# SBUF placement of the attention working buffers in a hand-synchronised two-block transformer kernel

A Trainium2 kernel in raw Bass, reviewed for correctness before it was run.

## The reference

~~~python
import math
import jax, jax.numpy as jnp
from jax import lax
import numpy as np
D_MODEL = 1024
BATCH = 1
SEQ = 512
DEPTH = 1
HEAD_DIM = 64
D_MIX = D_MODEL
D_ATTN = D_MIX // 2
D_SGU = D_MIX - D_ATTN
N_ATTN_HEADS = D_ATTN // HEAD_DIM
N_SGU_GROUPS = D_SGU // HEAD_DIM
SGU_GROUP_DIM = D_SGU // N_SGU_GROUPS
D_IN_PROJ = 3 * D_ATTN + 2 * D_SGU
DILATED_BRANCHES = ((128, 1), (512, 4), (2048, 16))
SGU_CHUNK = 128
D_FF = 4 * D_MODEL
N_REL_BUCKETS = 32
REL_MAX_DISTANCE = 1024
RMS_EPS = 1e-6
LN_EPS = 1e-5
NEG_INF = -1e30
def rms_norm(x, g):
    xf = x.astype(jnp.float32)
    y = xf * lax.rsqrt(jnp.mean(xf * xf, axis=-1, keepdims=True) + RMS_EPS)
    return (y * g.astype(jnp.float32)).astype(x.dtype)
def layer_norm(x, g, b):
    xf = x.astype(jnp.float32)
    mu = jnp.mean(xf, axis=-1, keepdims=True)
    xc = xf - mu
    y = xc * lax.rsqrt(jnp.mean(xc * xc, axis=-1, keepdims=True) + LN_EPS)
    return (y * g.astype(jnp.float32) + b.astype(jnp.float32)).astype(x.dtype)
def t5_bucket(rel):
    half = N_REL_BUCKETS // 2
    max_exact = half // 2
    ret = jnp.where(rel > 0, half, 0)
    n = jnp.abs(rel)
    nf = jnp.maximum(n, 1).astype(jnp.float32)
    large = max_exact + (jnp.log(nf / max_exact) / math.log(REL_MAX_DISTANCE / max_exact)
                         * (half - max_exact)).astype(jnp.int32)
    large = jnp.minimum(large, half - 1)
    return ret + jnp.where(n < max_exact, n, large)
def dilated_window_branch(q, k, v, rel_bias, window, dil):
    B, S, H, Dh = q.shape
    half = window // (2 * dil)
    blk = half
    L = S // dil
    nb = -(-L // blk)
    Lp = nb * blk
    def to_blocks(t):
        t = t.reshape(B, L, dil, H, Dh).transpose(0, 2, 1, 3, 4)
        t = jnp.pad(t, ((0, 0), (0, 0), (0, Lp - L), (0, 0), (0, 0)))
        return t.reshape(B, dil, nb, blk, H, Dh)
    def neighbourhood(t):
        tp = jnp.pad(t, ((0, 0), (0, 0), (1, 1), (0, 0), (0, 0), (0, 0)))
        return jnp.concatenate([tp[:, :, :-2], tp[:, :, 1:-1], tp[:, :, 2:]], axis=3)
    qb = to_blocks(q)
    kw = neighbourhood(to_blocks(k))
    vw = neighbourhood(to_blocks(v))
    q_local = jnp.arange(blk)
    k_local = jnp.arange(3 * blk) - blk
    rel = k_local[None, :] - q_local[:, None]
    bias = rel_bias[t5_bucket(rel * dil)].astype(jnp.float32)
    k_idx = jnp.arange(nb)[:, None] * blk + k_local[None, :]
    valid = (jnp.abs(rel) <= half)[None] & ((k_idx >= 0) & (k_idx < L))[:, None, :]
    s = jnp.einsum('brnqhd,brnkhd->brnhqk', qb, kw).astype(jnp.float32)
    s = s + bias.transpose(2, 0, 1)
    s = jnp.where(valid[:, None], s, NEG_INF)
    m = jnp.max(s, axis=-1, keepdims=True)
    p = jnp.exp(s - m)
    den = jnp.sum(p, axis=-1, keepdims=True)
    o = jnp.einsum('brnhqk,brnkhd->brnqhd', (p / den).astype(v.dtype), vw)
    lse = (m + jnp.log(den))[..., 0].transpose(0, 1, 2, 4, 3)
    o = o.reshape(B, dil, Lp, H, Dh)[:, :, :L].transpose(0, 2, 1, 3, 4).reshape(B, S, H, Dh)
    lse = lse.reshape(B, dil, Lp, H)[:, :, :L].transpose(0, 2, 1, 3).reshape(B, S, H)
    return o, lse
def dilated_attention(q, k, v, rel_bias):
    outs, lses = [], []
    for window, dil in DILATED_BRANCHES:
        o, l = dilated_window_branch(q, k, v, rel_bias, window, dil)
        outs.append(o)
        lses.append(l)
    w = jax.nn.softmax(jnp.stack(lses, axis=0), axis=0)
    return jnp.einsum('ibsh,ibshd->bshd', w.astype(q.dtype), jnp.stack(outs, axis=0))
def spatial_gating(u, v, ln_g, ln_b, w_s, b_s):
    B, S, _ = u.shape
    nc = S // SGU_CHUNK
    v = layer_norm(v, ln_g, ln_b).reshape(B, nc, SGU_CHUNK, N_SGU_GROUPS, SGU_GROUP_DIM)
    mixed = jnp.einsum('gts,bnsgc->bntgc', w_s, v) + b_s.T[None, None, :, :, None]
    return u * mixed.reshape(B, S, D_SGU)
def hybrid_layer(x, g_pre_mix, w_in, sgu_ln_g, sgu_ln_b, sgu_w, sgu_b, w_out, g_post_mix,
                 g_pre_ffn, w_ff1, w_ff2, g_post_ffn, rel_bias):
    B, S, _ = x.shape
    h = rms_norm(x, g_pre_mix)
    z = h @ w_in
    q, k, v, zu, zv = jnp.split(
        z, [D_ATTN, 2 * D_ATTN, 3 * D_ATTN, 3 * D_ATTN + D_SGU], axis=-1)
    q = q.reshape(B, S, N_ATTN_HEADS, HEAD_DIM) * (HEAD_DIM ** -0.5)
    k = k.reshape(B, S, N_ATTN_HEADS, HEAD_DIM)
    v = v.reshape(B, S, N_ATTN_HEADS, HEAD_DIM)
    attn = dilated_attention(q, k, v, rel_bias).reshape(B, S, D_ATTN)
    sgu = spatial_gating(jax.nn.gelu(zu), jax.nn.gelu(zv), sgu_ln_g, sgu_ln_b, sgu_w, sgu_b)
    mix = jnp.concatenate([attn, sgu], axis=-1) @ w_out
    x = x + rms_norm(mix, g_post_mix)
    h = rms_norm(x, g_pre_ffn)
    f = jnp.square(jax.nn.relu(h @ w_ff1)) @ w_ff2
    return x + rms_norm(f, g_post_ffn)
def first_inputs(seed: int = 0) -> dict:
    key = jax.random.key(seed)
    ks = jax.random.split(key, 16)
    f32 = jnp.float32
    def nrm(k, shape, scale):
        return jax.random.normal(k, shape, f32) * scale
    def gain(k, shape):
        return 1.0 + 0.05 * jax.random.normal(k, shape, f32)
    return {
        "x": jax.random.normal(ks[0], (BATCH, SEQ, D_MODEL), f32),
        "g_pre_mix": gain(ks[1], (DEPTH, D_MODEL)),
        "w_in": nrm(ks[2], (DEPTH, D_MODEL, D_IN_PROJ), D_MODEL ** -0.5),
        "sgu_ln_g": gain(ks[3], (DEPTH, D_SGU)),
        "sgu_ln_b": nrm(ks[4], (DEPTH, D_SGU), 0.02),
        "sgu_w": nrm(ks[5], (DEPTH, N_SGU_GROUPS, SGU_CHUNK, SGU_CHUNK), SGU_CHUNK ** -0.5),
        "sgu_b": gain(ks[6], (DEPTH, N_SGU_GROUPS, SGU_CHUNK)),
        "w_out": nrm(ks[7], (DEPTH, D_MIX, D_MODEL), D_MIX ** -0.5),
        "g_post_mix": gain(ks[8], (DEPTH, D_MODEL)),
        "g_pre_ffn": gain(ks[9], (DEPTH, D_MODEL)),
        "w_ff1": nrm(ks[10], (DEPTH, D_MODEL, D_FF), D_MODEL ** -0.5),
        "w_ff2": nrm(ks[11], (DEPTH, D_FF, D_MODEL), D_FF ** -0.5),
        "g_post_ffn": gain(ks[12], (DEPTH, D_MODEL)),
        "rel_bias": nrm(ks[13], (N_REL_BUCKETS, N_ATTN_HEADS), 0.5),
    }
def first_block(x, g_pre_mix, w_in, sgu_ln_g, sgu_ln_b, sgu_w, sgu_b, w_out, g_post_mix,
              g_pre_ffn, w_ff1, w_ff2, g_post_ffn, rel_bias):
    for layer in range(DEPTH):
        x = hybrid_layer(x, g_pre_mix[layer], w_in[layer], sgu_ln_g[layer], sgu_ln_b[layer],
                         sgu_w[layer], sgu_b[layer], w_out[layer], g_post_mix[layer],
                         g_pre_ffn[layer], w_ff1[layer], w_ff2[layer], g_post_ffn[layer],
                         rel_bias)
    return x
DEPTH_2 = 2
CHUNK = 64
EPS = 1e-6
D_CONV = D_MODEL // 2
N_CONV_GROUPS = 4
CONV_WIDTH = 31
D_POOL = D_MODEL // 2
POOL_WINDOWS = (2, 4, 8, 16)
N_POOL_GROUPS = len(POOL_WINDOWS)
POOL_GROUP = D_POOL // N_POOL_GROUPS
HG_HEADS = 8
HG_DK = D_MODEL // HG_HEADS
HG_DV = HG_DK
D_HG = HG_HEADS * HG_DK
D_FF_2 = -(-8 * D_MODEL // (3 * 256)) * 256
N_EVEN = (DEPTH_2 + 1) // 2
N_ODD = DEPTH_2 // 2
def rmsnorm(x, g):
    xf = x.astype(jnp.float32)
    y = xf * lax.rsqrt(jnp.mean(xf * xf, axis=-1, keepdims=True) + EPS)
    return (y * g.astype(jnp.float32)).astype(x.dtype)
def layernorm(x, g, b):
    xf = x.astype(jnp.float32)
    mu = jnp.mean(xf, axis=-1, keepdims=True)
    var = jnp.mean(jnp.square(xf - mu), axis=-1, keepdims=True)
    y = (xf - mu) * lax.rsqrt(var + EPS)
    return (y * g.astype(jnp.float32) + b.astype(jnp.float32)).astype(x.dtype)
def swiglu_ffn(h, w1, w3, w2):
    return (jax.nn.silu(h @ w1) * (h @ w3)) @ w2
def conv_pool_mixer(h, w_in, dw_w, dw_b, ln_g, ln_b, pool_w, pool_scale, w_out):
    B, T, _ = h.shape
    z = h @ w_in
    a_val = z[..., :D_CONV]
    a_gate = z[..., D_CONV:2 * D_CONV]
    u = z[..., 2 * D_CONV:]
    a = a_val * jax.nn.sigmoid(a_gate)
    a = lax.conv_general_dilated(
        a, dw_w[:, None, :].astype(a.dtype), window_strides=(1,),
        padding=[(CONV_WIDTH - 1, 0)],
        dimension_numbers=('NWC', 'WIO', 'NWC'),
        feature_group_count=D_CONV) + dw_b
    a = jax.nn.silu(layernorm(a, ln_g, ln_b))
    ug = u.reshape(B, T, N_POOL_GROUPS, POOL_GROUP)
    cs = jnp.cumsum(ug.astype(jnp.float32), axis=1)
    cs = jnp.pad(cs, ((0, 0), (1, 0), (0, 0), (0, 0)))
    t = jnp.arange(T)
    means = []
    for g, w in enumerate(POOL_WINDOWS):
        lo = jnp.maximum(t + 1 - w, 0)
        s = cs[:, 1:, g] - cs[:, lo, g]
        cnt = jnp.minimum(t + 1, w).astype(jnp.float32)[:, None]
        means.append(s / cnt)
    pooled = jnp.stack(means, axis=2)
    d = (pooled - ug.astype(jnp.float32)).astype(u.dtype)
    p = jnp.einsum('btgc,gcd->btgd', d, pool_w).reshape(B, T, D_POOL) * pool_scale
    return jnp.concatenate([a, p], axis=-1) @ w_out
def hgrn2_mixer(h, w_in, lb, gn_g, w_out):
    B, T, _ = h.shape
    NC = T // CHUNK
    z = h @ w_in
    q, f_raw, i, g = jnp.split(z, 4, axis=-1)
    f = lb + (1.0 - lb) * jax.nn.sigmoid(f_raw.astype(jnp.float32))
    log_f = jnp.log(f)
    k = 1.0 - f
    def to_chunks(a, dh):
        a = a.astype(jnp.float32).reshape(B, NC, CHUNK, HG_HEADS, dh)
        return a.transpose(1, 0, 3, 2, 4)
    qc = to_chunks(q, HG_DK)
    kc = to_chunks(k, HG_DK)
    vc = to_chunks(i, HG_DV)
    bc = jnp.cumsum(to_chunks(log_f, HG_DK), axis=3)
    tril = jnp.tril(jnp.ones((CHUNK, CHUNK), dtype=bool))
    def step(S, inp):
        qt, kt, vt, bt = inp
        diff = bt[:, :, :, None, :] - bt[:, :, None, :, :]
        decay = jnp.exp(jnp.where(tril[:, :, None], diff, -jnp.inf))
        scores = jnp.einsum('bhtk,bhsk,bhtsk->bhts', qt, kt, decay)
        o = (jnp.einsum('bhts,bhsv->bhtv', scores, vt)
             + jnp.einsum('bhtk,bhkv->bhtv', qt * jnp.exp(bt), S))
        b_last = bt[:, :, -1:, :]
        S = (jnp.exp(b_last[:, :, 0, :])[..., None] * S
             + jnp.einsum('bhsk,bhsv->bhkv', kt * jnp.exp(b_last - bt), vt))
        return S, o
    S0 = jnp.zeros((B, HG_HEADS, HG_DK, HG_DV), jnp.float32)
    _, o = lax.scan(step, S0, (qc, kc, vc, bc))
    o = o.transpose(1, 0, 3, 2, 4).reshape(B, T, HG_HEADS, HG_DV)
    o = o * lax.rsqrt(jnp.mean(o * o, axis=-1, keepdims=True) + EPS)
    o = o * gn_g.astype(jnp.float32).reshape(HG_HEADS, HG_DV)
    o = o.reshape(B, T, D_HG).astype(h.dtype) * jax.nn.silu(g)
    return o @ w_out
def second_inputs(seed: int = 0) -> dict:
    key = jax.random.key(seed)
    ks = jax.random.split(key, 20)
    nrm = lambda k, shape, s: jax.random.normal(k, shape, jnp.float32) * s
    gain = lambda k, shape: 1.0 + 0.05 * jax.random.normal(k, shape, jnp.float32)
    d_in0 = 2 * D_CONV + D_POOL
    return {
        "x": jax.random.normal(ks[0], (BATCH, SEQ, D_MODEL), jnp.float32),
        "norm_mix_g": gain(ks[1], (DEPTH_2, D_MODEL)),
        "norm_ffn_g": gain(ks[2], (DEPTH_2, D_MODEL)),
        "final_g": gain(ks[3], (D_MODEL,)),
        "cp_w_in": nrm(ks[4], (N_EVEN, D_MODEL, d_in0), D_MODEL ** -0.5),
        "cp_dw_w": nrm(ks[5], (N_EVEN, CONV_WIDTH, D_CONV), CONV_WIDTH ** -0.5),
        "cp_dw_b": nrm(ks[6], (N_EVEN, D_CONV), 0.01),
        "cp_ln_g": gain(ks[7], (N_EVEN, D_CONV)),
        "cp_ln_b": nrm(ks[8], (N_EVEN, D_CONV), 0.01),
        "cp_pool_w": nrm(ks[9], (N_EVEN, N_POOL_GROUPS, POOL_GROUP, POOL_GROUP), POOL_GROUP ** -0.5),
        "cp_pool_scale": gain(ks[10], (N_EVEN, D_POOL)),
        "cp_w_out": nrm(ks[11], (N_EVEN, D_CONV + D_POOL, D_MODEL), (D_CONV + D_POOL) ** -0.5),
        "hg_w_in": nrm(ks[12], (N_ODD, D_MODEL, 4 * D_HG), D_MODEL ** -0.5),
        "hg_lb_logits": nrm(ks[13], (DEPTH_2, D_HG), 0.1),
        "hg_gn_g": gain(ks[14], (N_ODD, D_HG)),
        "hg_w_out": nrm(ks[15], (N_ODD, D_HG, D_MODEL), D_HG ** -0.5),
        "ffn_w1": nrm(ks[16], (DEPTH_2, D_MODEL, D_FF_2), D_MODEL ** -0.5),
        "ffn_w3": nrm(ks[17], (DEPTH_2, D_MODEL, D_FF_2), D_MODEL ** -0.5),
        "ffn_w2": nrm(ks[18], (DEPTH_2, D_FF_2, D_MODEL), D_FF_2 ** -0.5),
    }
def second_block(x, norm_mix_g, norm_ffn_g, final_g, cp_w_in, cp_dw_w, cp_dw_b,
              cp_ln_g, cp_ln_b, cp_pool_w, cp_pool_scale, cp_w_out, hg_w_in,
              hg_lb_logits, hg_gn_g, hg_w_out, ffn_w1, ffn_w3, ffn_w2):
    p = jax.nn.softmax(hg_lb_logits.astype(jnp.float32), axis=0)
    lower_bounds = jnp.cumsum(p, axis=0) - p[0:1]
    h = x
    for layer in range(DEPTH_2):
        hn = rmsnorm(h, norm_mix_g[layer])
        j = layer // 2
        if layer % 2 == 0:
            mix = conv_pool_mixer(hn, cp_w_in[j], cp_dw_w[j], cp_dw_b[j], cp_ln_g[j],
                                  cp_ln_b[j], cp_pool_w[j], cp_pool_scale[j], cp_w_out[j])
        else:
            mix = hgrn2_mixer(hn, hg_w_in[j], lower_bounds[layer], hg_gn_g[j], hg_w_out[j])
        h = h + mix
        h = h + swiglu_ffn(rmsnorm(h, norm_ffn_g[layer]), ffn_w1[layer], ffn_w3[layer], ffn_w2[layer])
    return rmsnorm(h, final_g)
def setup_inputs(seed=0):
    out = dict(first_inputs(seed))
    for name, value in second_inputs(seed + 1).items():
        if name != "x":
            out[name + "_2"] = value
    return out
def reference(
    x, g_pre_mix, w_in, sgu_ln_g, sgu_ln_b, sgu_w, sgu_b, w_out, g_post_mix, g_pre_ffn, w_ff1,
    w_ff2, g_post_ffn, rel_bias, norm_mix_g_2, norm_ffn_g_2, final_g_2, cp_w_in_2, cp_dw_w_2,
    cp_dw_b_2, cp_ln_g_2, cp_ln_b_2, cp_pool_w_2, cp_pool_scale_2, cp_w_out_2, hg_w_in_2,
    hg_lb_logits_2, hg_gn_g_2, hg_w_out_2, ffn_w1_2, ffn_w3_2, ffn_w2_2,
):
    x = first_block(
        x, g_pre_mix, w_in, sgu_ln_g, sgu_ln_b, sgu_w, sgu_b, w_out, g_post_mix, g_pre_ffn,
        w_ff1, w_ff2, g_post_ffn, rel_bias,
    )
    return second_block(
        x, norm_mix_g_2, norm_ffn_g_2, final_g_2, cp_w_in_2, cp_dw_w_2, cp_dw_b_2, cp_ln_g_2,
        cp_ln_b_2, cp_pool_w_2, cp_pool_scale_2, cp_w_out_2, hg_w_in_2, hg_lb_logits_2,
        hg_gn_g_2, hg_w_out_2, ffn_w1_2, ffn_w3_2, ffn_w2_2,
    )
_drawn_inputs = setup_inputs
def setup_inputs(seed=0):
    import zlib
    import numpy as np
    out = dict(_drawn_inputs(seed))
    spreads = {}
    factors = {'sgu_ln_b': 4.551,
     'cp_dw_b_2': 8.0,
     'cp_ln_g_2': 3.489,
     'cp_ln_b_2': 8.0,
     'cp_pool_scale_2': 2.801,
     'hg_gn_g_2': 3.664}
    for name, (base, spread) in spreads.items():
        noise = np.random.default_rng([zlib.crc32(name.encode()), seed]).standard_normal(out[name].shape)
        drawn = base * np.exp(spread * noise) if base else spread * noise
        out[name] = __import__('jax').numpy.asarray(drawn.astype(out[name].dtype))
    for name, factor in factors.items():
        out[name] = (out[name] * factor).astype(out[name].dtype)
    return out
~~~

## The kernel before

This version failed with a data race:

~~~text
RaceCondition: Single-core race (core 0)
READ(sgu_vt) without proper synchronization with prior op WRITE(sbias) which is DVE instruction #58, but this READ is only synchronized with DVE instructions through #55.
Prior Instruction I-7769 : DVE TENSOR_TENSOR_REDUCE_ADD_MAX wait:S[filled4]>=7 out=[dt.float32@sbias_set:[[1024, 128], [1, 512]], dt.float32@amax_set:[[8, 128], [1, 1]]] in=[dt.float32@ps_set+2048:[[4096, 128], [1, 512]], dt.float32@btab_set+384:[[7168, 128], [1, 512]], -300000000000000000000000000000000000000, 1] isa_opcode=174 verify=True op_name=TENSOR_TENSOR_REDUCE_ADD_MAX rd1_en=True subdim=0 shape=CustomDveShape.TTSS imm2=0.0 row=1 perf_max=0 stateful=False 
Current Instruction I-2861 :  PE Matmult wait:S[drained6]>=4 out=[dt.float32@ps_set+3072:[[4096, 64], [1, 128]]] in=[dt.float32@wsT_set:[[1024, 128], [1, 128]], dt.float32@sgu_vt_set:[[2048, 128], [1, 64]]] start_tensor_calc=True stop_tensor_calc=True tile_size=(128, 64) tile_position=(0, 0) 
~~~

Parts that the change does not touch are left out, as marked.

~~~python
import math
from contextlib import ExitStack
import numpy as np
import concourse.bass as bass
from concourse import mybir
ALU = mybir.AluOpType
ACT = mybir.ActivationFunctionType
F32 = mybir.dt.float32
F32R = mybir.dt.float32r
I32 = mybir.dt.int32
P = 128
SEQ = 512
D = 1024
KT = D // P
TT = SEQ // P
HEAD_DIM = 64
D_ATTN = D // 2
PAIRS = D_ATTN // P
N_HEADS = D_ATTN // HEAD_DIM
SGU_TILES = (D - D_ATTN) // P
D_FF = 4 * D
D_FF_2 = -(-8 * D // (3 * 256)) * 256
TAPS = 31
PAD = TAPS - 1
POOL_WINDOWS = (2, 4, 8, 16)
POOL_PAD = 16
HG_HEADS = D // P
WIN = 128
LEVELS = [1, 2, 4, 8, 16, 32, 64]
HGOUT_ORDER = ((0, 0), (0, 2), (0, 4), (1, 0), (1, 2), (1, 4), (0, 6), (1, 6))
CPOUT_ORDER = ((0, 4), (0, 6), (1, 4), (1, 6), (0, 0), (0, 2), (1, 0), (1, 2))
N_BUCKETS = 32
REL_MAX = 1024
BRANCHES = ((128, 1), (512, 4), (2048, 16))
SKEW = SEQ + SEQ - P
COPIES = 16
LOG_TABLES = "natural_log_exp_and_others"
RING = 4
COLS = 512
AHEAD = 2
FFN_GROUPS = D_FF // COLS
GLU_GROUPS = D_FF_2 // 256
U_ZV = 0
U_QKV = U_ZV + 4
U_WOUT = U_QKV + 4 * PAIRS
U_FFN = U_WOUT + 8
U_CPIN = U_FFN + 8 * FFN_GROUPS
U_CPOUT = U_CPIN + 12
U_GLU = [U_CPOUT + 8, 0]
U_HGIN = U_GLU[0] + 6 * GLU_GROUPS
U_HGOUT = U_HGIN + 4 * HG_HEADS
U_GLU[1] = U_HGOUT + 8
UNITS = U_GLU[1] + 6 * GLU_GROUPS
VECTORS = (("g_pre_mix", 8), ("g_post_mix", 8), ("g_pre_ffn", 8), ("g_post_ffn", 8),
           ("norm_mix_g_2", 16), ("norm_ffn_g_2", 16), ("final_g_2", 8), ("sgu_ln_g", 4),
           ("sgu_ln_b", 4), ("cp_dw_b_2", 4), ("cp_ln_g_2", 4), ("cp_ln_b_2", 4),
           ("cp_pool_scale_2", 4), ("hg_gn_g_2", 8), ("hg_lb_logits_2", 16))
COL = {}
for _name, _n in VECTORS:
    COL[_name] = sum(n for _, n in VECTORS[:len(COL)])
N_VEC = sum(n for _, n in VECTORS)
class Banks:
    def __init__(self):
        self.count = [0] * 8
        self.first = {}
        self.per = {}
    def stage(self, name, uses, repeats=1):
        n = [0] * 8
        for tag, b in uses:
            n[b] += 1
            self.first[name, tag] = (b, self.count[b] + n[b])
        for tag, b in uses:
            self.per[name, tag] = n[b]
        for b in range(8):
            self.count[b] += n[b] * repeats
    def bank(self, name, tag):
        return self.first[name, tag][0]
    def nth(self, name, tag, turn=0):
        k = self.first[name, tag][1]
        return k if isinstance(turn, int) and turn == 0 else turn * self.per[name, tag] + k
    def before(self, name, tag, turn=0):
        return self.nth(name, tag, turn) - 1
def bank_plan():
    b = Banks()
    up = [(("m", m), m) for m in range(4)]
    b.stage("start", [("vec", 4), ("rel0", 6), ("rel1", 7)] + [(("x", k), k) for k in range(KT)]
            + [("rs", 4), (("tmp", 0), 5), (("tmp", 1), 6)])
    b.stage("zv", up)
    b.stage("small", [("taps", 5), ("ws0", 4), ("ws1", 5)])
    b.stage("zvnorm", [("mean", 4), ("var", 5)])
    b.stage("qkv0", up)
    b.stage("sgu", [(("vt", j), 4 + j) for j in range(4)] + [(("mix", j), 6 + j % 2) for j in range(4)])
    b.stage("qkv", up, PAIRS - 1)
    b.stage("att", [("vtok", 6)] + [(("s", i), 4 + i % 2) for i in range(8)]
            + [(("t", i), 6) for i in range(8)] + [(("o", e), 7) for e in range(2)] + [("oT", 7)], PAIRS)
    out = [(("h", h, m), 4 * h + m) for h in range(2) for m in range(4)]
    b.stage("wout", out)
    b.stage("norm1", [("sum", 0)])
    b.stage("norm2", [("sum", 3)])
    down = [(("d", h, m), 4 + m) for h in range(2) for m in range(4)]
    b.stage("ffn0", [(("m", m), 4 + m) for m in range(4)])
    b.stage("ffnup", up, FFN_GROUPS - 1)
    b.stage("ffndown", down, FFN_GROUPS)
    b.stage("norm3", [("sum", 0)])
    b.stage("norm4", [("sum", 4)])
    b.stage("cpin", [(("g", 0, m), m) for m in range(4)] + [(("g", 2, m), 4 + m) for m in range(4)]
            + [(("g", 1, m), (4, 3, 5, 2)[m]) for m in range(4)] + [(("taps", j), (0, 1, 6)[j]) for j in range(3)]
            + [("odd", 4)] + [(("pool", j), (0, 2, 3, 5)[j]) for j in range(4)]
            + [("mean", 5), ("conv", 7), ("var", 7)])
    b.stage("cpout", out)
    b.stage("norm5", [("sum", 4)])
    b.stage("glu0", up + down, GLU_GROUPS)
    b.stage("norm6", [("sum", 4)])
    b.stage("hgin", up, HG_HEADS)
    b.stage("hg", [("vt", 5), ("own", 7)] + [(("s", i), (4, 5, 7)[i % 3]) for i in range(len(LEVELS))]
            + [("ket", 5), ("u", 6), ("o", 6), ("sum", 4)], HG_HEADS)
    b.stage("hgout", out)
    b.stage("norm7", [("sum", 4)])
    b.stage("glu1", up + down, GLU_GROUPS)
    b.stage("end", [("sum", 7)] + [(("y", t, h), 4 * h + t) for h in range(2) for t in range(TT)])
    return b
def build(nc, x, w, vec, sgu_w, sgu_b, rel_bias, dw_w, pool_w, ident_c, onehot_c, lnmult_c,
          poolinv_c, mask_c, diag_c, scratch, out):
    banks = bank_plan()
    nth, before = banks.nth, banks.before
    with ExitStack() as ctx:
        def sb(name, shape, dt=F32, scope=ctx):
            return scope.enter_context(nc.sbuf_tensor(name, shape, dt))
        def sem(name):
            return ctx.enter_context(nc.semaphore(name))
        raw = sb("raw", [P, RING, 2, COLS])
        whi = sb("whi", [P, RING, 2, COLS], F32R)
        wlo = sb("wlo", [P, RING, 2, COLS], F32R)
        xT = sb("xT", [P, KT, SEQ])
        h_hi = sb("h_hi", [P, KT, SEQ], F32R)
        h_lo = sb("h_lo", [P, KT, SEQ], F32R)
        ident = sb("ident", [P, P])
        ones = sb("ones", [P, P])
        vecs = sb("vecs", [P, N_VEC])
        taps = sb("taps", [P, TAPS, 4])
        eps6 = sb("eps6", [P, 1])
        eps5 = sb("eps5", [P, 1])
        lbt = sb("lbt", [P, 8, HG_HEADS])
        hcol = sb("hcol", [P, HG_HEADS, 4])
        mask = sb("mask", [P, len(LEVELS), 64], I32)
        diag = sb("diag", [P, P], I32)
        poolinv = sb("poolinv", [P, 4, POOL_PAD])
        rs = sb("rs", [P, SEQ])
        sq = sb("sq", [P, 2, SEQ])
        ss = sb("ss", [P, SEQ])
        with ExitStack() as s:
            xin = sb("xin", [P, TT, D], scope=s)
            onehot = sb("onehot", [N_BUCKETS, 1024], scope=s)
            lnmult = sb("lnmult", [N_HEADS, 1024], scope=s)
            relrow = sb("relrow", [N_HEADS, 1024], scope=s)
            wsin = sb("wsin", [P, 8, P], scope=s)
        m_hi = sb("m_hi", [P, KT, SEQ], F32R)
        m_lo = sb("m_lo", [P, KT, SEQ], F32R)
        with ExitStack() as s:
            btab = sb("btab", [P, N_HEADS, SKEW], scope=s)
            with ExitStack() as before_zv:
                vrows = sb("vrows", [N_VEC, P], scope=before_zv)
                trows = sb("trows", [TAPS * 4, P], scope=before_zv)
                relb = sb("relb", [N_BUCKETS, N_HEADS], scope=before_zv)
                xsq = sb("xsq", [P, D], scope=before_zv)
                xss = sb("xss", [P, TT], scope=before_zv)
                xrs = sb("xrs", [P, TT], scope=before_zv)
                xdiag = sb("xdiag", [P, TT, P], scope=before_zv)
            k_lo = sb("k_lo", [P, 2, SEQ], F32R, scope=s)
            vT = sb("vT", [P, SEQ], scope=s)
            ug = sb("ug", [P, SEQ], scope=s)
            with ExitStack() as before_pairs:
                sgu_vt = sb("sgu_vt", [P, TT, SEQ], scope=before_pairs)
                wsT = sb("wsT", [P, 8, P], scope=before_pairs)
            sbias = sb("sbias", [P, 2, SEQ], scope=s)
            prob = sbias
            probT = sb("probT", [P, 2, SEQ], scope=s)
            vtok = sb("vtok", [P, SEQ], scope=s)
            onorm = sb("onorm", [P, TT, P], scope=s)
            q_parts = sb("q_parts", [P, 2, SEQ], F32R, scope=s)
            k_his = sb("k_his", [P, 2, SEQ], F32R, scope=s)
            gsum = ug
            gv = sb("gv", [P, 4, SEQ], scope=s)
            sgub = sb("sgub", [P, 4, P], scope=s)
            amax = sb("amax", [P, 8], scope=s)
            nmax = sb("nmax", [P, 8], scope=s)
            den = sb("den", [P, 8], scope=s)
            rden = sb("rden", [P, 8], scope=s)
        with ExitStack() as s:
            acc = sb("acc", [P, KT, SEQ], scope=s)
            relu = sb("relu", [P, 2, SEQ], scope=s)
            hid = sb("hid", [P, 2, SEQ], scope=s)
        with ExitStack() as s:
            apad = sb("apad", [P, 4, PAD + SEQ], scope=s)
            conv = sb("conv", [P, 4, SEQ], scope=s)
            csig = sb("csig", [P, 2, SEQ], scope=s)
            csum = sb("csum", [P, SEQ], scope=s)
            upad = sb("upad", [P, 4, POOL_PAD + SEQ], scope=s)
            late = sb("late", [P, 8, SEQ], scope=s)
            wsum = sb("wsum", [P, 2, POOL_PAD + SEQ], scope=s)
            pmean = sb("pmean", [P, SEQ], scope=s)
            pdiff = sb("pdiff", [P, 4, SEQ], scope=s)
            poolw = sb("poolw", [P, 4, P], scope=s)
            crs = sb("crs", [P, SEQ], scope=s)
        tapdiag = late[:, :, :].rearrange("p a (b c) -> p (a b) c", c=P)
        csq, pout = late[:, 0:4, :], pdiff
        with ExitStack() as s:
            gate = sb("gate", [P, 2, SEQ], scope=s)
            silu = sb("silu", [P, 2, SEQ], scope=s)
            ghid = sb("ghid", [P, 2, SEQ], scope=s)
        with ExitStack() as s:
            sgf = sb("sgf", [P, SEQ], scope=s)
            sgg = sb("sgg", [P, SEQ], scope=s)
            gT = sb("gT", [P, SEQ], scope=s)
            gs = sb("gs", [P, SEQ], scope=s)
            qh = sb("qh", [P, SEQ], scope=s)
            kk = sb("kk", [P, SEQ], scope=s)
            iT = sb("iT", [P, SEQ], scope=s)
            fT = sb("fT", [P, SEQ], scope=s)
            vh = sb("vh", [P, SEQ], scope=s)
            qd = sb("qd", [P, SEQ], scope=s)
            spans = sb("spans", [P, SEQ], scope=s)
            keT = sb("keT", [P, 3 * P], scope=s)
            state = sb("state", [P, 3 * P], scope=s)
            score = sb("score", [P, SEQ], scope=s)
            hsq = sb("hsq", [P, SEQ], scope=s)
            hln = sb("hln", [P, SEQ], scope=s)
            hrs = hln
            hn = ho = hsq
            fcol = sb("fcol", [P, 4], scope=s)
            gcol = sb("gcol", [P, 1], scope=s)
        with ExitStack() as s:
            yT = sb("yT", [P, KT, SEQ], scope=s)
            otok = sb("otok", [P, TT, D], scope=s)
            yrs = sb("yrs", [P, TT], scope=s)
        ps = ctx.enter_context(nc.psum_tensor("ps", [P, 8, 512], F32))
        def bank(stage, tag):
            return ps[:, banks.bank(stage, tag), :]
        filled = [sem(f"filled{b}") for b in range(8)]
        drained = [sem(f"drained{b}") for b in range(8)]
        x_in = [sem(f"x_in{t}") for t in range(TT)]
        gains_in = sem("gains_in")
        small_in = sem("small_in")
        consts_in = sem("consts_in")
        xss_ready = sem("xss_ready")
        xrs_ready = sem("xrs_ready")
        xdiag_ready = sem("xdiag_ready")
        sgu_in = sem("sgu_in")
        poolw_in = sem("poolw_in")
        rel_out = sem("rel_out")
        btab_in = [sem(f"btab_in{g}") for g in range(2)]
        rel_in = sem("rel_in")
        unit_in = [sem(f"unit_in{i}") for i in range(RING)]
        unit_hi = sem("unit_hi")
        unit_lo = sem("unit_lo")
        unit_begun = sem("unit_begun")
        set_up = sem("set_up")
        lb_step = sem("lb_step")
        lb_exp = sem("lb_exp")
        sq_ready = sem("sq_ready")
        sq_used = sem("sq_used")
        rs_ready = sem("rs_ready")
        hi_ready = sem("hi_ready")
        lo_ready = sem("lo_ready")
        h32_ready = sem("h32_ready")
        h32_lo = sem("h32_lo")
        post_step = sem("post_step")
        x_ready = sem("x_ready")
        gelu_v = sem("gelu_v")
        sgu_step = sem("sgu_step")
        sgu_sq = sem("sgu_sq")
        gsum_step = sem("gsum_step")
        csum_step = sem("csum_step")
        sgu_y = sem("sgu_y")
        ug_ready = sem("ug_ready")
        sg_ready = sem("sg_ready")
        sg_hi = sem("sg_hi")
        sg_lo = sem("sg_lo")
        neg_ready = sem("neg_ready")
        qk_hi = sem("qk_hi")
        qk_lo = sem("qk_lo")
        k_zero = sem("k_zero")
        prob_ready = sem("prob_ready")
        den_inv = sem("den_inv")
        onorm_ready = sem("onorm_ready")
        o_hi = sem("o_hi")
        hid_ready = sem("hid_ready")
        hid_hi = sem("hid_hi")
        hid_lo = sem("hid_lo")
        csig_ready = sem("csig_ready")
        apad_ready = sem("apad_ready")
        tapdiag_ready = sem("tapdiag_ready")
        conv_ready = sem("conv_ready")
        crs_ready = sem("crs_ready")
        tap_done = [sem(f"tap_done{j}") for j in range(3)]
        odd_done = sem("odd_done")
        win_step = sem("win_step")
        pdiff_ready = sem("pdiff_ready")
        pout_ready = sem("pout_ready")
        pout_hi = sem("pout_hi")
        pout_lo = sem("pout_lo")
        cln_step = sem("cln_step")
        cln_sq = sem("cln_sq")
        cln_y = sem("cln_y")
        cs_ready = sem("cs_ready")
        cs_hi = sem("cs_hi")
        cs_lo = sem("cs_lo")
        gate_a = sem("gate_a")
        gate_b = sem("gate_b")
        silu_ready = sem("silu_ready")
        ghid_ready = sem("ghid_ready")
        ghid_hi = sem("ghid_hi")
        ghid_lo = sem("ghid_lo")
        fcol_ready = sem("fcol_ready")
        gcol_ready = sem("gcol_ready")
        sgf_ready = sem("sgf_ready")
        sgg_ready = sem("sgg_ready")
        kk_ready = sem("kk_ready")
        gs_ready = sem("gs_ready")
        fT_ready = sem("fT_ready")
        qd_ready = sem("qd_ready")
        spans_ready = sem("spans_ready")
        grown = sem("grown")
        state_ready = sem("state_ready")
        placing = sem("placing")
        hsq_ready = sem("hsq_ready")
        hln_ready = sem("hln_ready")
        hrs_ready = sem("hrs_ready")
        ho_ready = sem("ho_ready")
        ho_hi = sem("ho_hi")
        ho_lo = sem("ho_lo")
        y_ready = sem("y_ready")
        yrs_ready = sem("yrs_ready")
        out_done = sem("out_done")
        def levels(t, m):
            return t.rearrange("p (n two m) -> p n two m", two=2, m=m)
        def span(i):
            m = LEVELS[i]
            if i == 0:
                return fT[:, :]
            return spans[:, SEQ - 2 * SEQ // m:SEQ - SEQ // m]
        window_span = spans[:, SEQ - 2 * TT:SEQ - TT]
        def own_rows(e):
            return slice(HEAD_DIM * e, HEAD_DIM * (e + 1))
        def tile_of(t, p):
            return t[:, p, :] if isinstance(p, int) else t[:, bass.ds(p, 1), :].squeeze(1)
        block = ctx.enter_context(nc.Block())
        @block.sync
        def _(sp):
            for t in range(TT):
                sp.dma_start(xin[:, t, :], x[t * P:(t + 1) * P, :]).then_inc(x_in[t], 16)
                if t == 0:
                    sp.dma_start(ident[:, :], ident_c).then_inc(gains_in, 16)
                    sp.dma_start(vrows[:, :], vec).then_inc(gains_in, 16)
                    for dst, src in ((relb[:, :], rel_bias), (onehot[:, :], onehot_c), (lnmult[:, :], lnmult_c)):
                        sp.dma_start(dst, src).then_inc(rel_in, 16)
            def load(first, j, halves, turn=0, per=0):
                u = first + j
                if u >= RING:
                    sp.wait_ge(unit_lo, turn * per + (u - RING + 1))
                for a, src in enumerate(halves):
                    dst = raw[:, u % RING, a, :]
                    if len(src.shape) == 3:
                        dst = dst.rearrange("p (b c) -> p b c", b=src.shape[1])
                    sp.dma_start(dst, src).then_inc(unit_in[u % RING], 16)
            def rows(name):
                return w[name].rearrange("(k p) n -> p k n", p=P)
            def pieces(name, kts, c0):
                v = rows(name)
                return [v[:, k, bass.ds(c0, COLS)] for k in kts]
            wi = w["w_in"].rearrange("(k p) (b c) -> p k b c", p=P, c=D_ATTN)
            for j in range(4):
                load(U_ZV, j, [wi[:, 2 * j + a, 4, :] for a in range(2)])
            for i in range(2):
                b = banks.bank("start", f"rel{i}")
                sp.wait_ge(drained[b], nth("start", f"rel{i}"))
# ... lines 377 to 527 left out
        def _(act):
# ... lines 529 to 535 left out
            def square(i, k, tile):
                if k >= 2:
                    act.wait_ge(sq_used, KT * (i - 1) + k - 1)
                act.activation(sq[:, k % 2, :], tile, ACT.Square).then_inc(sq_ready, 1)
            def inv_rms(i):
                b = banks.bank(f"norm{i}", "sum")
# ... lines 542 to 623 left out
            def attend(p, u_count, units, before_it, following=None):
# ... lines 625 to 631 left out
                for i in range(8):
                    act.wait_ge(neg_ready, p * 8 + (i + 1))
                    act.activation(prob[:, i % 2, :], sbias[:, i % 2, :], ACT.Exp, bias=nmax[:, i:i + 1],
                                   accum_out=den[:, i:i + 1]).then_inc(prob_ready, 1)
                    if i % 2:
# ... lines 637 to 853 left out
        def _(pe):
# ... lines 855 to 897 left out
            def norm_sum(i):
                b = banks.bank(f"norm{i}", "sum")
                pe.wait_ge(drained[b], before(f"norm{i}", "sum"))
                if i in (1, 3):
                    pe.wait_ge(sq_used, KT * i - 1)
                    pe.matmul(ps[:, b, :], ones[:, :], ss[:, :], start=True, stop=False)
                    pe.wait_ge(sq_ready, KT * i)
                    pe.matmul(ps[:, b, :], ones[:, :], sq[:, (KT - 1) % 2, :], start=False, stop=True).then_inc(filled[b], 1)
                else:
                    pe.wait_ge(sq_used, KT * i)
# ... lines 908 to 991 left out
            def attend(p, units, before_it, following=None):
                def turn(i):
                    pe.wait_ge(prob_ready, p * 8 + (i + 1))
                    pe.wait_ge(drained[6], before("att", ("t", i), p))
                    for k in range(TT):
                        mm = pe.transpose(ps[:, 6, k * P:(k + 1) * P], prob[:, i % 2, k * P:(k + 1) * P], ident[:, :])
                    mm.then_inc(filled[6], 1)
                def values(i):
# ... lines 1000 to 1172 left out
            def core(n, dense, before_it):
                L = len(LEVELS)
# ... lines 1175 to 1274 left out
        def _(dve):
# ... lines 1276 to 1285 left out
            def sum_square(i, k):
                if k:
                    dve.wait_ge(sq_ready, KT * (i - 1) + k + 1)
                if k == 1:
                    dve.tensor_tensor(ss[:, :], sq[:, 0, :], sq[:, 1, :], ALU.add).then_inc(sq_used, 2)
                elif k:
                    dve.wait_ge(sq_used, KT * (i - 1) + k)
                    dve.tensor_tensor(ss[:, :], ss[:, :], sq[:, k % 2, :], ALU.add).then_inc(sq_used, 1)
            def tiles_for_norm(n, i, make, name, off=0):
                for half in range(2):
# ... lines 1296 to 1425 left out
            def biased(i, p):
# ... lines 1427 to 1429 left out
                tab = btab[:, 2 * p + e, (3 - t) * P:(3 - t) * P + SEQ]
                dve.tensor_tensor_reduce(sbias[:, i % 2, :], ps[:, b, :], tab, 1.0, -3e38, ALU.add, ALU.max,
                                         amax[:, i:i + 1]).then_inc(drained[b], 1)
                dve.wait_ge(drained[b], nth("att", ("s", i), p))
# ... lines 1434 to 1752 left out
            def core(n, before_it, last=False):
                L = len(LEVELS)
# ... lines 1755 to 1882 left out
WEIGHTS = ("w_in", "w_out", "w_ff1", "w_ff2", "cp_w_in_2", "cp_w_out_2", "hg_w_in_2", "hg_w_out_2",
           "ffn_w1_2", "ffn_w3_2", "ffn_w2_2")
def kernel(**inputs):
# ... lines 1886 to 1889 left out
    def take(name, a):
        arrays[name] = np.ascontiguousarray(a)
        return nc.dram_tensor(name, arrays[name].shape, mybir.dt.from_np(arrays[name].dtype), kind="ExternalInput").ap()
# ... lines 1893 to 1904 left out
    scratch = nc.dram_tensor("bias_rows", (N_HEADS, COPIES, 1025), F32, kind="Internal").ap()
    out = nc.dram_tensor("out_0", (SEQ, D), F32, kind="ExternalOutput").ap()
# ... lines 1907 to 1910 left out
~~~

## The change

The kernel overlays short-lived SBUF tensors by closing allocation scopes, and the attention score buffer had been landing on the transposed gating values while TensorE still needed them. This version stops allocating a separate score buffer. The biased scores and their in-place exponentials now live in `sq`, the two-slot scratch for squared tiles, which has the same shape and is idle between the norms. That removes the reported overlap and saves 4 KiB per partition.

~~~diff
--- before.py
+++ after.py
@@ -171,10 +171,9 @@
             ug = sb("ug", [P, SEQ], scope=s)
             with ExitStack() as before_pairs:
                 sgu_vt = sb("sgu_vt", [P, TT, SEQ], scope=before_pairs)
                 wsT = sb("wsT", [P, 8, P], scope=before_pairs)
-            sbias = sb("sbias", [P, 2, SEQ], scope=s)
-            prob = sbias
+            sbias = prob = sq
             probT = sb("probT", [P, 2, SEQ], scope=s)
             vtok = sb("vtok", [P, SEQ], scope=s)
             onorm = sb("onorm", [P, TT, P], scope=s)
             q_parts = sb("q_parts", [P, 2, SEQ], F32R, scope=s)
~~~

## The check

The check is the build for the chip, then a run in the instruction-level simulator with its race detector on. The run must end, and the outputs must be finite and agree with the reference within bounds. The ways it can end:

A. it passes
B. a data race: two accesses to the same memory (SBUF, PSUM or DRAM) that nothing orders, a PSUM bank conflict among them
C. a semaphore race: a wait that different increments can meet, or an increment or clear that is not ordered with a wait and can change what the wait sees
D. deadlock or hang: instructions wait on each other for ever, whether the build finds the cycle, the simulator stops, or the run times out
E. NaN or inf turns up in an output or on the way
F. wrong values: finite, but they differ from the reference by more than the check allows
G. a read of memory that was never written or still holds another tile's data, or an access out of bounds
H. the build refuses the kernel: no space, an operand or instruction that the hardware rules do not allow, or a check of the builder such as low-precision accumulation
I. the chip stops the program with an error

## The review, before the run

**Overlay map.** Offsets are per partition, counted from the end of `btab`.
- `k_lo` occupies 0–4K, `vT` 4–6K and `ug` 6–8K.
- In the closed scope, `sgu_vt` occupies 8–16K and `wsT` 16–20K.
- Before the change, the space was refilled by `sbias` 8–12K, `probT` 12–16K, `vtok` 16–18K and `onorm` 18–20K. That is exactly 12K, so `q_parts` began at 20K, clear of the closed scope.
- After the change, `probT` is 8–12K, `vtok` 12–14K, `onorm` 14–16K, **`q_parts` 16–20K** and `k_his` 20–24K.

`q_parts` now covers `wsT` byte for byte.

**`q_parts` against `wsT` (least trust).** `wsT` is written from the "small" transposes and read by the gating mix matmuls. The old trace fixes the order of the mix. The DVE op waits `filled4>=7`. Bank 4 is used by vec, x4, rs, ws0, mean and vt0, and then by s0 as the seventh. That op was already recorded when the first mix matmul (bank 6, `wsT` offset 0) ran.

TensorE therefore issues score 0 of pair 0 before mix 0. Score 0 needs its own plane of this pair's `q_parts`, so that plane must be complete by then. When mix 0 reads `wsT`, it reads pair 0's query parts. If the two planes are the hi and lo parts, groups 0–3 get hi and groups 4–7 get lo. The spatial weights are lost.

**Is this a race or only wrong data?** TensorE must have waited for the query parts that score 0 reads (`qk_hi`, `qk_lo`) before score 0, and the mix follows in TensorE program order. The clobbering write is therefore ordered before the read.

The write over `wsT` also looks ordered. The query projection drains after PE fills its bank. By plan, PE has by then passed the zvnorm uses of banks 4 and 5, which wait for the ws0 and ws1 drains. Pair 1's write of `q_parts` must follow pair 0's last score, which is after the mix. The detector should stay silent unless one of these elided waits is weaker than the plan suggests.

**`sbias = prob = sq`.**
- Inside attention, the writers and readers are the same as before: DVE `biased`, ACT `Exp`, PE `turn`. The slots `i % 2` and the semaphores are also unchanged.
- Any earlier use of `sq` in the value normalisation ends before vt0. That precedes s0 on bank 4, and `biased` waits for s0.
- In norm1, `square` writes slots 0 and 1 without a `sq_used` wait. Its input depends on finished output-projection banks, which need the last pair's attention output. `turn(7)` is therefore already past. Safe.
- `sq_ready` and `sq_used` counts do not change.

**`probT`, `vtok`, `onorm` over `sgu_vt`.** Bank 6 is ordered mix0, mix2, vtok, then t0–t7. The drains that write `vtok` and `probT` wait for fills behind the mixes. Mix 3 is on bank 7. If the four mixes are issued together, it also precedes vtok. `onorm` is written later still. Probably safe, but this is the second place to doubt.

**`k_his`, `gv`, `sgub` and the small columns.** They only move down 4K and meet nothing live. `k_his` starts where `wsT` ends.

**Later scopes.** `acc`, `relu` and `hid` total 24K and lie inside the 28K of `btab`. The convolution scope comes long after. Safe.

**Space, shapes and dtypes.** SBUF use falls. `sq` is float32 `[P, 2, SEQ]`, the same as the removed tensor. The build should accept it.

**Initialisation and NaN.** The clobbered bytes are initialised finite query values, and the fp32 matmul reads them without complaint. No inf or NaN source appears.

**Numerics.** `sgu_w` entries are about 0.088, and summed over 128 tokens they give a mix of order one. Replacing them with unrelated numbers changes the gating half of the first mixer by order one. The later norms do not hide this.

Chances: A 3%, B 21%, C 1%, D 1%, E 2%, F 66%, G 4%, H 1%, I 1%.

Forecast: F.

## The result

The version read memory that it had not written, or went out of bounds.

~~~text
RuntimeError: Attempt to read data for sbuf tensor wsT (id: 45) accessed memory that's potentially conflicting with
  - q_parts (line 128, 
~~~

## The repair

A later version passed the same check. Against the failing version:

~~~diff
--- before.py
+++ after.py
@@ -165,23 +165,23 @@
                 xsq = sb("xsq", [P, D], scope=before_zv)
                 xss = sb("xss", [P, TT], scope=before_zv)
                 xrs = sb("xrs", [P, TT], scope=before_zv)
                 xdiag = sb("xdiag", [P, TT, P], scope=before_zv)
             k_lo = sb("k_lo", [P, 2, SEQ], F32R, scope=s)
             vT = sb("vT", [P, SEQ], scope=s)
             ug = sb("ug", [P, SEQ], scope=s)
             with ExitStack() as before_pairs:
                 sgu_vt = sb("sgu_vt", [P, TT, SEQ], scope=before_pairs)
-                wsT = sb("wsT", [P, 8, P], scope=before_pairs)
             sbias = prob = sq
             probT = sb("probT", [P, 2, SEQ], scope=s)
             vtok = sb("vtok", [P, SEQ], scope=s)
             onorm = sb("onorm", [P, TT, P], scope=s)
+            wsT = sb("wsT", [P, 8, P], scope=s)
             q_parts = sb("q_parts", [P, 2, SEQ], F32R, scope=s)
             k_his = sb("k_his", [P, 2, SEQ], F32R, scope=s)
             gsum = ug
             gv = sb("gv", [P, 4, SEQ], scope=s)
             sgub = sb("sgub", [P, 4, P], scope=s)
             amax = sb("amax", [P, 8], scope=s)
             nmax = sb("nmax", [P, 8], scope=s)
             den = sb("den", [P, 8], scope=s)
             rden = sb("rden", [P, 8], scope=s)
~~~

## Which parts matter

Each of these was run through the same check:

- only the part of the repair at lines 179 to 179 (from `q_parts = sb("q_parts", [P, 2, SEQ], F32R, scope=s)`) of the failing version: was refused by the build ("ValueError: Tensor name 'wsT' already used (TensorDebugInfo(tensor_name='wsT', format='NHC', shape=VecI64([128, 8, 128]))) /   line 1907, in kernel: build(nc, x, w, vec, *rest, scratch, out) /   line 179, in build: wsT = sb("wsT", [P, 8, P], scope=s)")

## Why

The change deletes one allocation, `sbias = sb("sbias", [P, 2, SEQ], scope=s)`, and makes `sbias = prob = sq`. That removes the reported overlap of `sbias` with `sgu_vt`. It also moves every later tensor of scope `s` down by 4 KiB per partition, and one of them lands on `wsT`, which is still in use.

`sgu_vt` and `wsT` sit in `with ExitStack() as before_pairs:`. That scope closes in Python before the working buffers are allocated, so their bytes are handed out again. The allocator itself is not printed; the tool's message agrees with this reading. Take offsets per partition, counted from the end of `btab`. `k_lo`, `vT` and `ug` use 0–8 KiB, `sgu_vt` (8 KiB) uses 8–16, and `wsT` (4 KiB) uses 16–20.

- Before: `sbias` 8–12, `probT` 12–16, `vtok` 16–18, `onorm` 18–20, `q_parts` from 20. The four refilling buffers total 12 KiB, exactly the closed scope, so `q_parts` lay clear of it.
- Failing version: `probT` 8–12, `vtok` 12–14, `onorm` 14–16, `q_parts` 16–20. `q_parts` covers `wsT` exactly.

`wsT` is still read after that space has been reused. The earlier trace shows the reader: a PE `Matmult` with `wsT` and `sgu_vt` as inputs, output at `ps_set+3072` (bank 6), wait `S[drained6]>=4`. By the bank plan the first four uses of bank 6 are rel0, x6, tmp1 and vt2, so this is mix 0. In that run a DVE write with wait `S[filled4]>=7` was already recorded. The seventh use of bank 4 is score 0, after vec, x4, rs, ws0, mean and vt0. So in that version PE ran score 0 before mix 0.

If score 0 reads `q_parts`, as the name suggests (the lines are left out), what it reads of `q_parts` was written by then. The read of `wsT` therefore finds bytes that belong to `q_parts`. That is what the message says: a read of `wsT` "accessed memory that's potentially conflicting with" `q_parts`.

The repair is one move in two halves. It deletes `wsT` from `before_pairs` and allocates it with `scope=s` between `onorm` and `q_parts`. `probT`, `vtok` and `onorm` still fill 8–16 KiB over `sgu_vt`, `wsT` gets 16–20 KiB in its own right, and `q_parts` returns to 20 KiB. `wsT` keeps its old offset, but no other tensor of the attention scope can now be given its bytes. This is a cure, not a silenced check. It gives back the 4 KiB that the failing version had saved.

The insertion run alone was refused with "Tensor name 'wsT' already used", so the deletion must go with it. The deletion alone was not run. The repaired version passes with `sbias = prob = sq` unchanged, so reusing `sq` was not the fault.

The evidence does not settle which `wsT` read raised the error, nor which lines write `q_parts`, and the message is cut off. No run shows what numbers the failing version would have produced.

## On a chip

It would probably do harm: the gating matmuls would multiply by query data in place of the spatial weights, and give finite wrong results with no error. This rests on the overlay arithmetic, on the order in the earlier trace and on score 0 reading `q_parts`, together with the Trainium skill's page "TensorE: Matmul & The Clock Gate", which says that matmuls start and complete in program order. Nothing shown ran on a chip.

## The review in hindsight

The review named the cause but chose the wrong letter. Its overlay map is right: "`q_parts` now covers `wsT` byte for byte." It also drew the order of score 0 before mix 0 correctly from the `filled4>=7` wait.

The step that went wrong is "The clobbered bytes are initialised finite query values, and the fp32 matmul reads them without complaint." It assumed that a simulator read only cares whether bytes were written. The simulator also refuses a plain matmul's read of bytes that belong to another tensor. `wsT` and `q_parts` come from two separate `sb(...)` calls, so a read through the name `wsT` of bytes taken over by `q_parts` is refused at the read, before any output can be compared.

Having concluded that the writes were ordered and that the read found overwritten bytes, the review should have moved its weight from F to G; it gave G 4%. Its second place of doubt, `probT`, `vtok` and `onorm` over `sgu_vt`, is unchanged in the version that passed.

## What to carry to other kernels

When an allocation is removed from a stack of overlaid SBUF scopes, recompute the offset of every later tensor against every closed scope whose tensors are still read. A tensor may lie clear of a closed scope merely because sizes happen to match, as `q_parts` did before the change with 12 KiB against 12 KiB. A tensor that is read after its space is reused belongs in the outer scope with bytes of its own. When a plain matmul's read through one tensor's name is found to come, in order, after another separately named tensor has overwritten its bytes, expect this simulator to stop at the read rather than let wrong values reach the comparison.
